# A change to a kernel

A Trainium2 kernel in Tile. Each change is traced through the code before it is run; then its result is given, and at the end why.

## The inputs

From the reference program:

~~~python
D_MODEL = 2048
BATCH = 1
SEQ = 256
DEPTH = 2
MIX_WIDTH = D_MODEL
GLA_HEADS = 8
GLA_DV = (MIX_WIDTH // 2) // GLA_HEADS
GLA_DK = GLA_DV // 2
GLA_GATE_RANK = 16
GLA_GATE_TAU = 16.0
GLA_CHUNK = 64
SB_HEADS = 8
SB_DH = (MIX_WIDTH // 2) // SB_HEADS
SB_BLOCK = 128
D_FF = 4 * D_MODEL
EPS = 1e-6
COL_SIZES = (
    GLA_HEADS * GLA_DK,
    GLA_HEADS * GLA_DK,
    GLA_HEADS * GLA_DV,
    GLA_HEADS * GLA_DV,
    GLA_GATE_RANK,
    SB_HEADS * SB_DH,
    SB_HEADS * SB_DH,
    SB_HEADS * SB_DH,
)
D_IN = sum(COL_SIZES)
COL_SPLITS = tuple(int(v) for v in np.cumsum(COL_SIZES)[:-1])
kernel_name = "hybrid_gla_stickbreaking_parallel_heads"
_drawn_inputs = setup_inputs
def setup_inputs(seed: int = 0) -> dict:
    key = jax.random.key(seed)
    ks = jax.random.split(key, 16)
    f32 = jnp.float32
    nrm = lambda k, shape, s: jax.random.normal(k, shape, f32) * s
    gain = lambda k, shape: 1.0 + 0.02 * jax.random.normal(k, shape, f32)
    return {
        "x": jax.random.normal(ks[0], (BATCH, SEQ, D_MODEL), f32),
        "attn_norm": gain(ks[1], (DEPTH, D_MODEL)),
        "w_in": nrm(ks[2], (DEPTH, D_MODEL, D_IN), D_MODEL ** -0.5),
        "w_gate_up": nrm(ks[3], (DEPTH, GLA_GATE_RANK, GLA_HEADS * GLA_DK), GLA_GATE_RANK ** -0.5),
        "b_gate": nrm(ks[4], (DEPTH, GLA_HEADS * GLA_DK), 0.1),
        "gla_out_norm": gain(ks[5], (DEPTH, GLA_DV)),
        "sb_q_norm": gain(ks[6], (DEPTH, SB_DH)),
        "sb_k_norm": gain(ks[7], (DEPTH, SB_DH)),
        "sb_out_norm": gain(ks[8], (DEPTH, SB_DH)),
        "w_o": nrm(ks[9], (DEPTH, MIX_WIDTH, D_MODEL), MIX_WIDTH ** -0.5),
        "mlp_norm": gain(ks[10], (DEPTH, D_MODEL)),
        "w_up": nrm(ks[11], (DEPTH, D_MODEL, D_FF), D_MODEL ** -0.5),
        "w_down": nrm(ks[12], (DEPTH, D_FF, D_MODEL), D_FF ** -0.5),
    }
def setup_inputs(seed=0):
    import zlib
    import numpy as np
    out = dict(_drawn_inputs(seed))
    spreads = {}
    factors = {'b_gate': 2.973,
     'gla_out_norm': 6.064,
     'sb_q_norm': 7.746,
     'sb_k_norm': 8.0,
     'sb_out_norm': 3.82}
    for name, (base, spread) in spreads.items():
        noise = np.random.default_rng([zlib.crc32(name.encode()), seed]).standard_normal(out[name].shape)
        drawn = base * np.exp(spread * noise) if base else spread * noise
        out[name] = __import__('jax').numpy.asarray(drawn.astype(out[name].dtype))
    for name, factor in factors.items():
        out[name] = (out[name] * factor).astype(out[name].dtype)
    return out
~~~

## The kernel

This version passes the check below. Parts that the changes do not touch are left out, as marked.

~~~python
import heapq
import math
from contextlib import ExitStack, nullcontext
import concourse.bass as bass
import concourse.tile as tile
from concourse import mybir
from concourse._compat import with_exitstack
from concourse.masks import make_identity
F32 = mybir.dt.float32
F32R = mybir.dt.float32r
BF16 = mybir.dt.bfloat16
AF = mybir.ActivationFunctionType
ALU = mybir.AluOpType
AX = mybir.AxisListType
P = 128
EPS = 1e-6
WARM0, WARM1 = 8, 6
DEPTH = 2
D = 2048
T = 256
NT = T // P
# ... lines 22 to 24 left out
DK = 64
DV = 128
CHUNK = 64
RANK = 16
GATE_TAU = 16.0
NEG = -1e30
C_GQ, C_GK, C_GV, C_GG = 0, 512, 1024, 2048
C_LR = 3072
C_SQ, C_SK, C_SV = 3088, 4112, 5136
class Plan:
    GAP = 0.06
    class Piece:
        def __init__(self, engine, length, fn, deps, lag):
            self.engine, self.length, self.fn, self.lag = engine, length, fn, lag
            self.deps = deps
            self.users = []
            for d in deps:
                d.users.append(self)
    def __init__(self):
        self.pieces = []
    def add(self, engine, length, fn, *deps, lag=0.0):
        flat = []
        for d in deps:
            flat.extend(d if isinstance(d, (list, tuple)) else [d])
        self.pieces.append(Plan.Piece(engine, length, fn, [d for d in flat if d], lag))
        return self.pieces[-1]
    def run(self):
        t = 0.0
        for p in self.pieces:
            if p.engine == "PE":
                p.due = t
                t += p.length
# ... lines 57 to 64 stand in the diff
        order, events, count = [], [], 0
        for p in self.pieces:
            if not p.deps:
                events.append((0.0, count, p))
                count += 1
        came = set()
        while events:
            now, _, p = heapq.heappop(events)
            if p is not None:
                if p.engine in ready:
                    heapq.heappush(ready[p.engine], (p.due, count, p))
                else:
                    came.add(p)
                count += 1
            for e in free:
                if free[e] > now + 1e-9:
                    continue
                if e in ready:
                    if not ready[e]:
                        continue
                    p = heapq.heappop(ready[e])[2]
                elif line[e] and line[e][0] in came:
                    p = line[e].pop(0)
# ... lines 88 to 124 left out
):
# ... lines 126 to 131 left out
    cpool = ctx.enter_context(tc.tile_pool(name="const", bufs=1, side="right"))
    xpool = ctx.enter_context(tc.tile_pool(name="resid", bufs=1, side="right"))
    apool = ctx.enter_context(tc.tile_pool(name="acts", bufs=19))
    ppool = ctx.enter_context(tc.tile_pool(name="parts", bufs=4))
    wpool = ctx.enter_context(tc.tile_pool(name="weights", bufs=3, side="right"))
# ... lines 137 to 140 left out
    def open_scope(space, **want):
        if space in scopes:
            scopes.pop(space).close()
        es = scopes[space] = ExitStack()
        for key, bufs in want.items():
            pools[key] = es.enter_context(
                tc.tile_pool(name=nm(key), bufs=bufs, reuse_waits="tile")
            )
    ctx.callback(lambda: scopes.pop("sbuf").close())
    def act_tile(dt, shape=(P, 4, T)):
        return apool.tile(list(shape), dt, tag="act", name=nm("act"))
    bpool = ctx.enter_context(
        tc.tile_pool(name="banks", bufs=1, space=PSUM, reuse_waits="tile")
    )
    turn_of = {"ps": 0, "acc": 0}
    def bank_tile(b, name):
        return bpool.tile([P, 512], F32, tag=f"b{b}", name=nm(name))
    def ps_tile():
        turn_of["ps"] += 1
        return bank_tile(4 + (turn_of["ps"] - 1) % 4, "ps")
    def acc_tile():
        turn_of["acc"] += 1
        b = 2 * ((turn_of["acc"] - 1) % 2)
# ... lines 164 to 170 stand in the diff
    def bank(m):
        return bank_tile((1, 6, 5, 7, 2, 4, 3, 8).index(m), f"m{m}_")
    open_scope("sbuf", att=1)
    def stat(n):
        return spool.tile([P, n], F32, tag=f"st{n}", name=nm("st"))
    def f32(ap):
        return ap.bitcast(F32)
    nc.scalar.preload_act_table_set("natural_log_exp_and_others")
    ident = cpool.tile([P, P], F32, name="ident")
    make_identity(nc, ident)
    ident16 = cpool.tile([P, P], BF16, name="ident16")
    mask16 = cpool.tile([P, P], BF16, name="mask16")
    tri = cpool.tile([P, P], F32R, name="tri")
    nones = cpool.tile([P, P], F32R, name="nones")
    gmask = cpool.tile([P, CHUNK], F32, name="gmask")
    reset = cpool.tile([P, T], F32, name="reset")
    kdz = {}
    def new_kdz():
        kdz["t"] = tmp("kdz", [P, 3, 512], bufs=1)
        nc.gpsimd.memset(kdz["t"], 0.0)
    def build_constants():
        nc.vector.tensor_copy(ident16, ident)
        nc.gpsimd.memset(mask16, 0.0)
        nc.gpsimd.affine_select(
            out=mask16, in_=mask16, compare_op=ALU.is_gt, fill=NEG,
            base=0, pattern=[[1, P]], channel_multiplier=-1,
        )
        tri_f, nones_f = tmp("t2", [P, P], bufs=4), tmp("t2", [P, P], bufs=4)
        nc.gpsimd.memset(tri_f, -1.0)
        nc.gpsimd.affine_select(
            out=tri_f, in_=tri_f, compare_op=ALU.is_ge, fill=0.0,
            base=0, pattern=[[-1, P]], channel_multiplier=1,
        )
        nc.vector.tensor_copy(tri, tri_f)
        nc.gpsimd.memset(nones_f, -1.0)
        nc.vector.tensor_copy(nones, nones_f)
        nc.gpsimd.memset(gmask, 1.0)
        for half in range(2):
            nc.gpsimd.affine_select(
                out=gmask[half * CHUNK : (half + 1) * CHUNK, :],
                in_=gmask[half * CHUNK : (half + 1) * CHUNK, :],
                compare_op=ALU.is_ge, fill=0.0,
                base=0, pattern=[[1, CHUNK]], channel_multiplier=-1,
            )
        nc.gpsimd.memset(reset, 1.0)
        nc.gpsimd.memset(
            reset.rearrange("p (n c) -> p n c", c=CHUNK)[:, :, 0:1], 0.0
        )
        new_kdz()
    NA = KT * DEPTH
    NB = NA + 4 * DEPTH
    graw = {}
    gcol = [cpool.tile([P, NA], F32, name="gcol_a"), cpool.tile([P, NB], F32, name="gcol_b")]
    cols = {}
    def load_gains(b, srcs):
        r = 0
        graw[b] = tmp("t2", [P, P], bufs=4)[: (NA, NB)[b]]
        for key, src, n in srcs:
            nc.sync.dma_start(
                graw[b][r : r + DEPTH * n, :], src.rearrange("l (k p) -> (l k) p", p=P)
# ... lines 231 to 233 left out
    def turn_gains(b):
        n = (NA, NB)[b]
        pg = ps_tile()
        nc.tensor.transpose(pg[:, :n], graw[b], ident[:n, :n])
        return nc.vector.tensor_copy(gcol[b], pg[:, :n]).ins
    def gain(key, l, k=0):
        b, r0, n = cols[key]
        c = r0 + l * n + k
        return gcol[b][:, c : c + 1]
    wg = cpool.tile([RANK + 1, 512], F32, name="wg")
    def load_gate_up(l):
        nc.sync.dma_start(wg[0:RANK], w_gate_up[l])
        nc.sync.dma_start(wg[RANK : RANK + 1], b_gate[l : l + 1, :])
    gqk = cpool.tile([P, DEPTH], F32, name="gqk")
    def load_small():
        load_gains(1, (
            ("sq", sb_q_norm, 1), ("sk", sb_k_norm, 1), ("mlp", mlp_norm, KT),
# ... lines 251 to 253 left out
    def finish_small():
        turn_gains(1)
        rq, rk = cols["sq"][1], cols["sk"][1]
        nc.vector.scalar_tensor_tensor(
            gqk, gcol[1][:, rq : rq + DEPTH], 1.0 / math.sqrt(DV),
            gcol[1][:, rk : rk + DEPTH], ALU.mult, ALU.mult,
        )
    xb = [xpool.tile([P, NT, 512], F32, name=f"xb{n}") for n in range(4)]
    xv = x.rearrange("b (t p) d -> p (b t) d", p=P)
    ov = out.rearrange("b (t p) d -> p (b t) d", p=P)
    def load_x(n, parts=1):
        w = 512 // parts
        for i in range(parts):
# ... lines 267 to 269 left out
    held = []
# ... lines 271 to 283 left out
    def inv_rms_parts(ss, n, width):
        v, y, t, t2, rr = stat(n), stat(n), stat(n), stat(n), stat(n)
        def mean():
            nc.vector.tensor_scalar(v, ss, 1.0 / width, EPS, ALU.mult, ALU.add)
        def root():
            nc.scalar.activation(y, v, AF.Ln)
            nc.scalar.activation(y, y, AF.Exp, scale=-0.5)
        def step():
            nc.vector.tensor_tensor(t, y, y, ALU.mult)
            nc.vector.scalar_tensor_tensor(t2, t, -0.5, v, ALU.mult, ALU.mult)
            nc.vector.scalar_tensor_tensor(rr, t2, 1.5, y, ALU.add, ALU.mult)
        return rr, (mean, root, step)
    def inv_rms(ss, n, width):
        rr, parts = inv_rms_parts(ss, n, width)
        for part in parts:
            part()
        return rr
    class Operand:
# ... lines 302 to 306 left out
            return self.t[i]
        def parts(self, k):
            t = self.t[k // 2]
# ... lines 310 to 317 stand in the diff
        def sums():
            a11, a21, a12, a22 = (t[:, k, r * P : (r + 1) * P] for k in range(2) for r in range(2))
            e.append(tmp("e", [P, 3, P], bufs=2))
            nc.vector.tensor_tensor(e[0][:, 2, :], a21, a11, ALU.subtract)
            nc.vector.tensor_tensor(a21, a21, a22, ALU.subtract)
            nc.vector.tensor_tensor(e[0][:, 0, :], a11, a21, ALU.subtract)
            nc.vector.tensor_tensor(e[0][:, 1, :], a12, e[0][:, 0, :], ALU.subtract)
        def high():
            if e:
                op.x[i] = tmp(tag, [P, 3, 2, P], F32R, bufs=3)
                todo.append((op.x[i], e[0]))
            todo.append((op.pair(i), t))
            for d, src in todo:
                nc.scalar.activation(d[:, :, 0, :], src, AF.Copy)
        def low():
            for d, src in todo:
                nc.vector.tensor_tensor(d[:, :, 1, :], src, f32(d[:, :, 0, :]), ALU.subtract)
        return sums, high, low
    def operand_parts(op, n, h2, key, l, place):
        i = 2 * n + h2
        got = []
        def turn():
            pt = place()
            for j in range(2):
                for tt in range(NT):
                    c = (2 * h2 + j) * P
                    nc.tensor.transpose(
                        pt[:, j * T + tt * P : j * T + (tt + 1) * P],
                        xb[n][:, tt, c : c + P], ident,
                    )
            got.extend((pt[:, j * T : (j + 1) * T], gain(key, l, 2 * i + j)) for j in range(2))
        def high():
            d = op.pair(i)
            for j, (src, g) in enumerate(got):
                his.append(
                    nc.scalar.activation(d[:, j, 0, :], src, AF.Copy, scale=g).ins
                )
        def low():
# ... lines 356 to 366 left out
    def norm_operand(op, n, key, l, sums=False):
        for h2 in range(2):
            turn, high, low, scaled = operand_parts(op, n, h2, key, l, ps_tile)
# ... lines 370 to 377 left out
        for tt in range(NT):
# ... lines 379 to 390 left out
        for _ in range(n):
            nc.tensor.transpose(pw[:, :P], ident, ident)
    def row_of(col):
        pb = ps_tile()
        for tt in range(NT):
# ... lines 396 to 398 left out
        row = tmp("row", [P, T], bufs=2)
        nc.vector.tensor_copy(row, pb[:, :T])
        return row
    def weight_parts(w2d, r0, c0, kt, width, fine=False, halves=1, order=lambda k: None):
        full = 2048 // kt
        raw = wpool.tile([P, kt, full], F32, tag="raw", name=nm("raw"))
        src = w2d[r0 : r0 + kt * P, c0 : c0 + width].rearrange("(k p) n -> p k n", p=P)
# ... lines 406 to 408 left out
        for s in range(2):
            hk = kt // 2
            hi = ppool.tile([P, hk, full], F32R, tag="whi", name=nm("whi"), bufs=4)
            lo = ppool.tile([P, hk, full], F32R, tag="wlo", name=nm("wlo"), bufs=4)
# ... lines 413 to 420 left out
                    newest["lo"] = nc.vector.tensor_tensor(
                        lo[:, q : q + step, :width], r, f32(h), ALU.subtract
                    ).ins
            yield hi, lo
    def unit(op, w2d, row0, c0, width, groups=(0, 1, 2, 3), hooks={}, fine=0, split=False, order=lambda i, k: None):
        acc = acc_tile()
        ng = len(groups)
        def mm(g, s, j, whi, wlo, tt):
            k = 4 * g + 2 * s + j
            first = g == groups[0] and s == 0 and j == 0
            last = g == groups[-1] and s == 1 and j == 1
# ... lines 432 to 445 left out
        for i, g in enumerate(groups):
            parts = ahead or prep(i)
            if (fine and not ahead) or (split and i == ng - 1):
                parts = list(parts)
# ... lines 450 to 465 left out
    def unit_t(op, w2d, c0):
        acc = acc_tile()
        for g in range(2):
            for s, (whi, wlo) in enumerate(weight_parts(w2d, 8 * g * P, c0, 8, 256)):
                for j in range(4):
                    k = 8 * g + 4 * s + j
                    xh, _ = op.parts(k)
# ... lines 473 to 504 left out
    def sb_qk(acc, c, nh, h0, rst, scale, dst, wait):
# ... lines 506 to 508 left out
        def part(tt):
            nc.scalar.activation(
                nat[:, tt, :w], acc[tt][:, c : c + w], AF.Copy, scale=rst[:, tt : tt + 1]
            )
            head_sums(ss[:, tt * nh : (tt + 1) * nh], nat[:, tt, :w], nh)
# ... lines 514 to 522 left out
        def turn(h):
            pt = ps_tile()
            for j in range(2):
                for tt in range(NT):
                    nc.tensor.transpose(
                        pt[:, j * T + tt * P : j * T + (tt + 1) * P],
                        nat[:, tt, (h + j) * P : (h + j + 1) * P], ident,
# ... lines 530 to 532 left out
            if scale is None:
                nc.vector.tensor_copy(d, s)
            else:
                nc.vector.tensor_scalar(d, s, scale, None, ALU.mult)
        for i, h in enumerate(range(0, nh, 2)):
            after(wait + i, lambda h=h: turn(h))
    def sb_scores(qT, kT, h):
        zA, zB = ps_tile(), ps_tile()
        for j in range(2):
            nc.tensor.matmul(
                zA[:, j * T : (j + 1) * T], kT[:, h + j, 0:P], qT[:, h + j, :],
                start=(j == 0), stop=False, skip_group_check=True,
            )
            nc.tensor.matmul(
                zB[:, j * P : (j + 1) * P], kT[:, h + j, P:T], qT[:, h + j, P:T],
                start=(j == 0), stop=False, skip_group_check=True,
            )
        for j in range(2):
            for o in (zA[:, j * T : j * T + P], zB[:, j * P : (j + 1) * P]):
                nc.tensor.matmul(
                    o, ident16, mask16, start=False, stop=(j == 1), skip_group_check=True
                )
        za, zb = zA, zB[:, :T]
        W = 3 * T
        a = tmp("ha", [P, W], bufs=1)
        nc.scalar.activation(a[:, : 2 * T], za, AF.Abs)
        nc.scalar.activation(a[:, 2 * T :], zb, AF.Abs)
        nc.scalar.activation(a, a, AF.Exp, scale=-1.0)
# ... lines 561 to 563 left out
        sph = tmp("hh", [P, W], F32R, bufs=1)
        spl = tmp("hl", [P, W], F32R, bufs=1)
        nc.scalar.activation(sph, a, AF.Copy)
        nc.vector.tensor_tensor(spl, a, f32(sph), ALU.subtract)
        return za, zb, sph, spl
    def sb_weights(za, zb, sph, spl):
        for part in (spl, sph):
            p0, p1 = part[:, : 2 * T], part[:, 2 * T :]
# ... lines 572 to 575 left out
            ):
                nc.tensor.matmul(
                    o, lhs, rhs, start=False, stop=(part is sph), skip_group_check=True
# ... lines 579 to 596 left out
    def norm_pair(po, o=None):
# ... lines 598 to 616 left out
        for tt in range(NT):
# ... lines 618 to 626 left out
    load_x(0, parts=2)
# ... lines 628 to 631 left out
    for l in range(DEPTH):
# ... lines 633 to 635 left out
        if l == 0:
# ... lines 637 to 648 left out
            after(2, build_constants)
# ... lines 650 to 652 left out
                hT, wl, 0, C_SV, 512, hooks=hooks, fine=1,
                order=lambda i, k: his[4 * i + (3 if i else k)] if i or k else None,
            )
            v = tmp("v4", [P, NT, 512], bufs=2)
            after(3, lambda a=uv, b=v: values(a, b))
        else:
            open_scope("sbuf", att=1)
            new_kdz()
            load_gate_up(l)
            uv = unit(
                hT, wl, 0, C_SV, 512,
                hooks={(0, s): lambda n=2 + s: norm_operand(hT, n, "attn", l) for s in range(2)},
            )
            v = tmp("v4", [P, NT, 512], bufs=2)
            values(uv, v)
        def sb_heads(g, qT, kT, v, first):
            state = {}
            def scores(hp):
                state[hp] = sb_scores(qT, kT, 2 * hp)
                after(3, lambda: weights(hp))
            def weights(hp):
                state[hp] = sb_weights(*state[hp])
                after(1, lambda: outs(hp))
            def outs(hp):
                po = ps_tile()
                for j in range(2):
                    sb_out(po, j, state[hp], v, 2 * hp + j)
                o = norm_pair(po)
                after(3, lambda: to_operand(mixed, 4 + 2 * g + hp, o, gain("so", l)))
            for hp in range(2):
                after(first[hp], lambda hp=hp: scores(hp))
# ... lines 684 to 688 left out
        lr = tmp("lr", [P, NT, RANK], bufs=1)
        for tt in range(NT):
            nc.vector.tensor_scalar(
                lr[:, tt, :], ua[tt][:, :RANK], rst[:, tt : tt + 1], None, ALU.mult
            )
        qT = act_tile(F32)
        sb_qk(ua, RANK, 2, 0, rst, gqk[:, l : l + 1], qT, 5)
        gt = {}
        def gate_rows():
            lrT = tmp("lrT", [RANK + 1, T], bufs=1)
            nc.gpsimd.memset(lrT, 1.0)
            plr = ps_tile()
            for tt in range(NT):
                nc.tensor.transpose(plr[:RANK, tt * P : (tt + 1) * P], lr[:, tt, :], ident)
            nc.vector.tensor_copy(lrT[:RANK, :], plr[:RANK, :T])
            gt["row"] = row_of(rst)
            gt["lrT"] = lrT
        def gates(b):
            if b == 0:
                gt["e"] = [act_tile(F32) for _ in range(3)]
                gt["dec"] = tmp("dec", [P, 4, 4], bufs=1)
            eb, enb, ekd = gt["e"]
            pl = ps_tile()
            for e in range(2):
                ee = 2 * b + e
                nc.tensor.matmul(
                    pl[:, e * T : (e + 1) * T], wg[:, ee * P : (ee + 1) * P], gt["lrT"],
                    start=(e == 0), stop=True, skip_group_check=True,
                )
            a = tmp("t2", [P, 512], bufs=4)
            nc.scalar.activation(a, pl, AF.Abs)
            nc.scalar.activation(a, a, AF.Exp, scale=-1.0)
            nc.scalar.activation(a, a, AF.Ln, bias=1.0)
            nc.vector.scalar_tensor_tensor(a, pl, 0.0, a, ALU.min, ALU.subtract)
            bc = tmp("t2", [P, 512], bufs=4)
            for e in range(2):
                es = slice(e * T, (e + 1) * T)
                nc.vector.tensor_tensor_scan(
                    bc[:, es], reset, a[:, es], 0.0, ALU.mult, ALU.add
                )
            bs = slice(2 * b, 2 * b + 2)
            def fl(t):
                return t[:, bs, :].rearrange("p e t -> p (e t)")
            nc.scalar.activation(fl(eb), bc, AF.Exp, scale=1.0 / GATE_TAU)
            nc.scalar.activation(fl(enb), bc, AF.Exp, scale=-1.0 / GATE_TAU)
            bc3 = bc.rearrange("p (n c) -> p n c", c=CHUNK)
            nc.vector.tensor_tensor(
                a.rearrange("p (n c) -> p n c", c=CHUNK),
                bc3[:, :, CHUNK - 1 : CHUNK].to_broadcast([P, 8, CHUNK]), bc3, ALU.subtract,
            )
            nc.scalar.activation(fl(ekd), a, AF.Exp, scale=1.0 / GATE_TAU)
            nc.gpsimd.tensor_copy(
                gt["dec"][:, bs, :],
                eb[:, bs, :].rearrange("p e (n c) -> p e n c", c=CHUNK)[:, :, :, CHUNK - 1],
            )
            rb = gt["row"].unsqueeze(1).to_broadcast([P, 2, T])
            for t in (eb, enb, ekd):
                nc.gpsimd.tensor_tensor(t[:, bs, :], t[:, bs, :], rb, ALU.mult)
# ... lines 747 to 762 left out
        dec = gt["dec"]
        qz = []
        for b in range(2):
# ... lines 766 to 769 left out
            for half in range(2):
                ps = slice(half * DK, (half + 1) * DK)
                nc.vector.scalar_tensor_tensor(
                    z[ps, :, half, :], t[ps], DK ** -0.5,
                    eb[ps, 2 * b : 2 * b + 2, :], ALU.mult, ALU.mult,
                )
            qz.append(z)
        ke, kd = act_tile(F32), act_tile(F32)
        for b in range(2):
            t = join(unit_t(hT, wl, C_GK + b * 256))
            bs = slice(2 * b, 2 * b + 2)
            nc.vector.tensor_tensor(ke[:, bs, :], t, enb[:, bs, :], ALU.mult)
            nc.vector.tensor_tensor(kd[:, bs, :], t, ekd[:, bs, :], ALU.mult)
        def turn_k(tt):
            pk = ps_tile()
            for e in range(4):
                nc.tensor.transpose(
                    pk[:, e * P : (e + 1) * P], kd[:, e, tt * P : (tt + 1) * P], ident
                )
            for half in range(2 - tt):
                ps = slice(half * CHUNK, (half + 1) * CHUNK)
                nc.vector.tensor_copy(kdz["t"][ps, 2 * tt + half, :], pk[ps, :])
        for tt in range(NT):
            after(1 + tt, lambda tt=tt: turn_k(tt))
        ons = {}
        def gla_pair(e, v, vc):
# ... lines 796 to 816 stand in the diff
                ps = slice(half * CHUNK, (half + 1) * CHUNK)
                sl = slice(n * CHUNK, (n + 1) * CHUNK)
                nc.tensor.matmul(
                    psc[ps, tt * P : (tt + 1) * P], ke[:, e, sl],
                    qz[e // 2][:, e % 2, :, sl],
                    start=(tt == 0), stop=True, skip_group_check=True,
                )
            sc = tmp("t2", [P, 512], bufs=4)
            sc3 = sc.rearrange("p (b c) -> p b c", c=P)
            for half in range(2):
                ps = slice(half * CHUNK, (half + 1) * CHUNK)
                off = slice((1 - half) * CHUNK, (2 - half) * CHUNK)
                nc.gpsimd.memset(sc3[ps, :, off], 0.0)
                nc.vector.tensor_tensor(
                    sc3[ps, :, ps],
                    psc[ps, : 4 * CHUNK].rearrange("p (b c) -> p b c", c=CHUNK),
                    gmask[ps, :].unsqueeze(1).to_broadcast([CHUNK, 4, CHUNK]), ALU.mult,
                )
# ... lines 835 to 860 stand in the diff
        for g in range(2):
            v = values(unit(hT, wl, 0, C_GV + g * 512, 512), tmp("v4", [P, NT, 512], bufs=2))
            for hp in range(2):
                after(1 + 3 * hp, lambda e=2 * g + hp, v=v, c=hp * 2 * P: gla_pair(e, v, c))
        ug = unit(hT, wl, 0, C_GG, 512)
        assert not held
        open_scope("sbuf", mlp=1)
        hm = Operand()
        ssq = new_ssq()
        ssq2 = new_ssq()
# ... lines 871 to 876 stand in the diff
        def vector(dst, a, b, *deps, op=ALU.add):
            return add("DVE", V1, lambda: combine(dst(), a(), b(), op), *deps)
        units = [("g", 0, 0), ("o", 0, 0), ("o", 0, 1)]
        units += [(k, q, n2) for q in range(4) for k in ("up", "down") for n2 in range(2)]
        def pair_order(u):
            if units[u][0] != "o":
                return range(8), {j for j in range(8) if fast(j)}
            if units[u][2] == 0:
                return (4, 5, 6, 7, 0, 1, 2, 3), {0, 1}
# ... lines 886 to 898 stand in the diff
            tot = stat(NT)
            rr, (mean, root, step) = inv_rms_parts(tot, NT, D)
            def total():
                nc.vector.tensor_reduce(tot, ss, AX.X, ALU.add)
                mean()
            a = add("DVE", 0.3, total, sq)
            b = add("ACT", 0.6, root, a)
            return rr, add("DVE", 0.4, step, b)
        def made(f, got, tag_fast, first):
            box = []
            def part(k):
                if not box:
                    box.extend(f())
                box[k]()
            e = first
            if tag_fast:
                e = add("DVE", 1.25, lambda: part(0), first)
            b = add("ACT", A1 * (2 if tag_fast else 1), lambda: part(1), e)
            return add("DVE", 1.1 if tag_fast else V1, lambda: part(2), b)
        def turned(n, h2, m, op, key, ll, sums=False):
            turn, high, low, scaled = operand_parts(op, n, h2, key, ll, lambda: bank(m))
            i = 2 * n + h2
            a = add("PE", 4 * TR, turn, x_done[n], free[m])
# ... lines 922 to 930 left out
        def weights(u, i):
            kind, q, n2 = units[u]
            if kind == "g":
                src = wl[4 * i * P : (4 * i + 4) * P, C_GG + 512 : C_GG + 1024]
            elif kind == "o":
                src = w_o[l][2 * i * P : (2 * i + 2) * P, n2 * 1024 : (n2 + 1) * 1024]
            elif kind == "up":
                c0 = q * 2048 + n2 * 1024
                src = w_up[l][2 * i * P : (2 * i + 2) * P, c0 : c0 + 1024]
            else:
                r0 = q * 2048 + 2 * i * P
                src = w_down[l][r0 : r0 + 2 * P, n2 * 1024 : (n2 + 1) * 1024]
            return src.rearrange("(k p) n -> p k n", p=P)
        def load(u, i):
            box = []
            x = len(raws)
            def fn():
                if x % 4 == 0:
                    box.append(tmp("raw2", [P, 2, 1024], bufs=1))
                else:
                    box.append(wpool.tile([P, 2, 1024], F32, tag="raw", name=nm("raw")))
                dst = box[0]
                if units[u][0] == "g":
                    dst = dst.rearrange("p k (c n) -> p (k c) n", c=2)
                nc.sync.dma_start(dst, weights(u, i))
            readers = []
# ... lines 957 to 983 stand in the diff
        def steps(u, j, is_fast, r, ld, readers):
            kind, q, _ = units[u]
            op = {"g": hT_now, "o": mixed, "up": hm, "down": up.get(q)}[kind]
            def blk(k, tt, j=j):
                sl = slice(tt * P, (tt + 1) * P)
                return lambda: (op.t[j][:, k, 0, sl], op.t[j][:, k, 1, sl])
            if kind == "g":
                for s in range(2):
                    yield parts(
                        lambda s=s: r()[:, s, :].rearrange("p (c n) -> p c n", c=2),
                        readers, ld,
                    ), [(m, [(blk(k, tt, 2 * j + s), k) for k in range(2)])
                        for tt, m in enumerate((1, 6))]
# ... lines 997 to 1002 stand in the diff
                        lambda c=c: r()[:, :, c * 512 : (c + 1) * 512], readers, ld
                    ), [(m, [(blk(k, tt), k) for k in range(2)]) for tt, m in enumerate(ms)]
                return
            box = {}
            def row(k):
# ... lines 1008 to 1010 left out
            def first():
                box["13"] = tmp("ts", [P, 2, 512], bufs=1)
                ends = r().rearrange("p k (c n) -> p (k c) n", c=2)[:, ::3, :]
                combine(box["13"], ends, b12().unsqueeze(1).to_broadcast([P, 2, 512]))
            def fourth():
                box["4"] = tmp("t4", [P, 512], bufs=1)
                combine(box["4"], b12(), r()[:, 1, :512])
            t13 = add("DVE", V2, first, ld, sums13[-1] if sums13 else [])
            t2 = vector(b12, lambda: box["13"][:, 0, :], lambda: r()[:, 1, 512:], t13)
            t4 = add("DVE", V1, fourth, t2, sums4[-1] if sums4 else [])
            readers.extend((t13, t2, t4))
            sums13.append([])
            sums4.append([])
            yield parts(lambda: row(1), readers, ld), [
                (2, [(blk(1, 0), 0)]), (3, [(ext(1), 1)]),
# ... lines 1026 to 1035 left out
        def product(m, blocks, box, begin, end):
            if begin:
                banks[m] = bank(m)
            for i, (a, c) in enumerate(blocks):
                ah, al = a()
                h, lo = box["h"][:, c], box["l"][:, c]
# ... lines 1042 to 1047 left out
        def down_tail(u):
            kind, q, n2 = units[u]
            end = kind == "down" and q == 3 and l + 1 == DEPTH
# ... lines 1051 to 1076 left out
            def half(c, p):
# ... lines 1078 to 1086 left out
        def up_tail(u):
# ... lines 1088 to 1104 left out
            def half(h, p):
                box["r", h] = []
                for tt, m in enumerate(((2, 4), (3, 8))[h]):
# ... lines 1108 to 1110 left out
                    def relu(tt=tt):
                        nc.scalar.activation(
                            box[h][:, tt, :], box[h][:, tt, :], AF.Relu,
                            scale=rr[:, tt : tt + 1],
                        )
                    box["r", h].append(add("ACT", A1, relu, a, rr_done))
            def turn(h):
                _, q, n2 = units[u]
# ... lines 1119 to 1148 left out
        def gate(g):
# ... lines 1150 to 1169 left out
            for hp in range(2):
# ... lines 1171 to 1190 left out
                def high(e=e, box=box):
# ... lines 1192 to 1194 left out
                def low(e=e, box=box):
# ... lines 1196 to 1204 left out
        def turn_gated():
            g, cost, turn, a, m, e, high, low, scaled, box = turns.pop(0)
# ... lines 1207 to 1211 left out
            else:
                b = add("ACT", A1, high, p)
                done["o", 0, e] = add("DVE", 0.7, low, b)
                free[m] = [b, done["o", 0, e]]
        def gate_copies(g, src, ready):
            def copy(tt):
                if tt == 0:
                    gates_t[g] = act_tile(F32, (P, NT, 512))
                nc.scalar.activation(
                    gates_t[g][:, tt, :], src(tt), AF.Copy, scale=rst[:, tt : tt + 1]
                )
            for tt in range(NT):
                gate_done[g, tt] = add(
                    "ACT", A1, lambda tt=tt: copy(tt), ready(tt), gate_done.get((g, 0))
                )
            gate(g)
        def g_tail(p):
            gate_copies(1, lambda tt: banks[(1, 6)[tt]], lambda tt: p[(1, 6)[tt]])
            for tt, m in enumerate((1, 6)):
                free[m] = [gate_done[1, tt]]
        for m in (5, 7, 1, 6, 2, 4, 3, 8):
            free[m] = []
# ... lines 1234 to 1240 stand in the diff
                tails[u] = (up_tail if kind == "up" else down_tail)(u)
            begun, p, k = set(), {}, 0
            lasts = [j for j in order if j in quick][-1]
# ... lines 1244 to 1265 stand in the diff
                        turn_gated()
                    if k < 2 and was and was[0] == "up":
                        tails[u - 1][2](k)
                    if k < 2 and was == ("o", 0, 0) or was == ("o", 0, 1) and k < 2:
                        n = 2 * was[2] + k
                        for h2 in range(2):
                            done["up", 0, 2 * n + h2] = turned(
                                n, h2, ((5, 7), (1, 6))[k][h2], hm, "mlp", l, sums=True
                            )
                    if u + 1 == len(units) and k < 2 and l + 1 < DEPTH:
# ... lines 1276 to 1282 stand in the diff
            if kind == "g":
                g_tail(p)
            if kind == "o" and n2 == 1:
                rr, rr_done = norm_end([squares(n, ssq) for n in range(4)], ssq)
        if l + 1 < DEPTH:
            st["rst"], _ = norm_end([squares(n, ssq2) for n in range(4)], ssq2)
        with tc.manual_schedule(engines=MANUAL):
# ... lines 1290 to 1295 left out
def build(shapes):
# ... lines 1297 to 1301 left out
    for name in _INS:
        shape, dtype = shapes[name]
        args.append(
            nc.dram_tensor(
# ... lines 1306 to 1308 left out
    for i, (shape, dtype) in enumerate(_OUTS):
        dt = _mybir.dt.from_np(_np.dtype(dtype))
        args.append(nc.dram_tensor(f"out_{i}_dram", shape, dt, kind="ExternalOutput").ap())
# ... lines 1312 to 1321 left out
~~~

## The check

Each version is built for the chip and then run in the instruction-level simulator with its race detector on. The run must end, and the outputs must be finite and agree with the reference within bounds. A version can fail by a data race, a semaphore race, a deadlock, NaN or inf, wrong values, a read of memory that it has not written, or a refusal by the build. The simulator fills memory that was never written with NaN and refuses most reads of bytes that still belong to an earlier tile. Tile gives a tile its slot at its first write; tiles of one tag take their slots in the order in which the code first writes them, while other ready work may be reordered; a deadlock over slots is found when the kernel is built.

## Change 1, to the kernel above

~~~diff
--- before.py
+++ after.py
@@ -57,8 +57,8 @@
         for p in reversed(self.pieces):
             if p.engine != "PE":
                 p.due = min([u.due for u in p.users], default=t) - p.length - p.lag - self.GAP
-        line = {e: [p for p in self.pieces if p.engine == e] for e in ("PE", "SP")}
-        free = dict.fromkeys(("PE", "SP", "DVE", "ACT"), 0.0)
+        line = {e: [p for p in self.pieces if p.engine == e] for e in ("PE", "SP", "POOL")}
+        free = dict.fromkeys(("PE", "SP", "POOL", "DVE", "ACT"), 0.0)
         left = {p: len(p.deps) for p in self.pieces}
         at = dict.fromkeys(self.pieces, 0.0)
         ready = {"DVE": [], "ACT": []}
@@ -164,7 +164,10 @@
         return [bank_tile(b, "acc"), bank_tile(b + 1, "acc")]
     ATT = ("v4", "lr", "lrT", "ha", "hh", "hl", "hA", "on", "dec", "S", "kdz", "row", "bc")
     MLP = ("whi5", "wlo5", "sxh", "sx", "ts", "t4", "raw2")
-    MANUAL = {mybir.EngineType.PE, mybir.EngineType.DVE, mybir.EngineType.Activation}
+    MANUAL = {
+        mybir.EngineType.PE, mybir.EngineType.DVE, mybir.EngineType.Activation,
+        mybir.EngineType.Pool,
+    }
     def tmp(tag, shape, dt=F32, bufs=2):
         pool = pools["att"] if tag in ATT else pools["mlp"] if tag in MLP else tpool
         return pool.tile(list(shape), dt, tag=tag, name=nm(tag), bufs=bufs)
@@ -310,8 +313,9 @@
             return t[:, k % 2, 0, :], t[:, k % 2, 1, :]
         def both(self, k):
             return self.t[k // 2][:, k % 2].rearrange("p a t -> p (a t)")
+    KINDS = "DFPFFDFP"
     def fast(i):
-        return i in (1, 3, 5)
+        return KINDS[i] == "F"
     def forms(op, i, t, tag):
         e = []
         todo = []
@@ -796,21 +800,20 @@
             pu = ps_tile()
             S = tmp("S", [P, 3, P], bufs=3)
             for n in range(3):
-                u = pu[:, n * P : (n + 1) * P]
                 for half in range(2):
                     ps = slice(half * DK, (half + 1) * DK)
                     nc.tensor.matmul(
-                        u[ps, :], kdz["t"][:, n, e * P + half * DK : e * P + (half + 1) * DK],
+                        pu[ps, n * P : (n + 1) * P],
+                        kdz["t"][:, n, e * P + half * DK : e * P + (half + 1) * DK],
                         v[:, n // 2, vc + half * P : vc + (half + 1) * P],
                         start=(n == 0), stop=True, skip_group_check=True,
                     )
-                if n == 0:
-                    nc.vector.tensor_copy(S[:, 0, :], u)
-                else:
-                    nc.vector.scalar_tensor_tensor(
-                        S[:, n, :], S[:, n - 1, :], dec[:, e, n : n + 1], u,
-                        ALU.mult, ALU.add,
-                    )
+            nc.vector.tensor_copy(S[:, 0, :], pu[:, :P])
+            for n in range(1, 3):
+                nc.vector.scalar_tensor_tensor(
+                    S[:, n, :], S[:, n - 1, :], dec[:, e, n : n + 1],
+                    pu[:, n * P : (n + 1) * P], ALU.mult, ALU.add,
+                )
             psc = ps_tile()
             for n in range(4):
                 tt, half = divmod(n, 2)
@@ -835,26 +838,22 @@
             after(2, lambda: gla_out(e, v, vc, S, sc))
         def gla_out(e, v, vc, S, sc):
             po = ps_tile()
-            first = True
-            for j in range(2):
-                for tt in range(NT):
-                    o = po[:, (2 * j + tt) * P : (2 * j + tt + 1) * P]
-                    nc.tensor.matmul(
-                        o, sc[:, (2 * tt + j) * P : (2 * tt + j + 1) * P],
-                        v[:, tt, vc + j * P : vc + (j + 1) * P],
-                        start=first, stop=False, skip_group_check=True,
-                    )
-                    first = False
-                    for half in range(2):
-                        n = 2 * tt + half
-                        if n == 0:
-                            continue
-                        c0 = n * CHUNK
-                        ps = slice(half * CHUNK, (half + 1) * CHUNK)
-                        nc.tensor.matmul(
-                            o[ps, :], qz[e // 2][:, e % 2, j, c0 : c0 + CHUNK], S[:, n - 1, :],
-                            start=False, stop=(half == 1), skip_group_check=True,
-                        )
+            def block(j, tt):
+                return po[:, (2 * j + tt) * P : (2 * j + tt + 1) * P]
+            for i, (tt, j) in enumerate((tt, j) for tt in range(NT) for j in range(2)):
+                nc.tensor.matmul(
+                    block(j, tt), sc[:, (2 * tt + j) * P : (2 * tt + j + 1) * P],
+                    v[:, tt, vc + j * P : vc + (j + 1) * P],
+                    start=(i == 0), stop=False, skip_group_check=True,
+                )
+            for n, j in ((1, 0), (2, 0), (1, 1), (2, 1), (3, 0), (3, 1)):
+                tt, half = divmod(n, 2)
+                ps = slice(half * CHUNK, (half + 1) * CHUNK)
+                nc.tensor.matmul(
+                    block(j, tt)[ps, :],
+                    qz[e // 2][:, e % 2, j, n * CHUNK : (n + 1) * CHUNK], S[:, n - 1, :],
+                    start=False, stop=(half == 1), skip_group_check=True,
+                )
             if e % 2 == 0:
                 ons["t", e // 2] = act_tile(F32, (P, 2, 512))
             ons[e] = norm_pair(po, ons["t", e // 2][:, e % 2, :])
@@ -871,6 +870,7 @@
         plan = Plan()
         add = plan.add
         MM, TR, V2, V1, A2, A1 = 0.227, 0.108, 1.15, 0.61, 1.0, 0.55
+        ADD, ADD_LAG = 1.3, 4.5
         RING, RAWS = 5, 4
         def combine(dst, a, b, op=ALU.add):
             nc.vector.tensor_tensor(dst, a, b, op)
@@ -886,13 +886,12 @@
             return (4, 5, 6, 0, 7, 1, 2, 3), {0, 1}
         banks = {}
         free = {}
-        whi, wlo, raws = [], [], []
+        used, raws = [], []
         up, done = {}, {}
         x_done = {}
         for _ in range(RING):
             p = add("PE", 12 * MM, None)
-            whi.append([p])
-            wlo.append([p])
+            used.append([p])
         def squares(n, ss):
             return add("ACT", 2 * A1, lambda: norm_squares(n, ss), x_done[n])
         def norm_end(sq, ss):
@@ -957,27 +956,33 @@
             piece = add("SP", 2.9, fn, raws[x - RAWS] if x >= RAWS else [], lag=4.6)
             raws.append(readers)
             return (lambda: box[0]), piece, readers
-        def parts(src, readers, deps, n=2):
+        def parts(src, readers, deps, n=2, again=None):
             box = {}
-            i = len(whi)
+            i = len(used)
             def part(tag):
                 if i % RING == 0:
                     return tmp(tag + "5", [P, 2, 512], F32R, bufs=1)
                 return ppool.tile([P, 2, 512], F32R, tag=tag, name=nm(tag), bufs=RING - 1)
             def high():
-                box["h"] = part("whi")
+                box["h"], box["l"] = part("whi"), part("wlo")
                 nc.scalar.activation(box["h"][:, :n], src(), AF.Copy)
             def low():
-                box["l"] = part("wlo")
                 nc.vector.tensor_tensor(
                     box["l"][:, :n], src(), f32(box["h"][:, :n]), ALU.subtract
                 )
-            h = add("ACT", A2 if n == 2 else A1, high, deps, whi[i - RING], last.get("h"))
-            lo = add("DVE", V2 if n == 2 else V1, low, h, wlo[i - RING], last.get("l"))
-            last.update(h=h, l=lo)
-            whi.append([lo])
-            wlo.append([])
-            readers.extend((h, lo))
+            def negated():
+                nc.scalar.activation(box["l"], f32(box["h"]), AF.Copy, scale=-1.0)
+            def added():
+                nc.gpsimd.dma_start(box["l"], again, accum_op=ALU.add)
+            h = add("ACT", A2 if n == 2 else A1, high, deps, used[i - RING], last.get("h"))
+            last["h"] = h
+            readers.append(h)
+            if again is None:
+                lo = add("DVE", V2 if n == 2 else V1, low, h)
+                readers.append(lo)
+            else:
+                lo = add("POOL", ADD, added, add("ACT", A2, negated, h), lag=ADD_LAG)
+            used.append([lo])
             return box, h, lo
         last = {}
         sums13, sums4 = [], []
@@ -997,6 +1002,17 @@
                 return
             def ext(i):
                 return lambda: (op.x[j][:, i, 0, :], op.x[j][:, i, 1, :])
+            if kind != "o" and KINDS[j] == "D":
+                src = weights(u, j)
+                for k in range(2):
+                    yield parts(
+                        lambda k=k: r()[:, k, :].rearrange("p (c n) -> p c n", c=2),
+                        readers, ld, again=src[:, k, :].rearrange("p (c n) -> p c n", c=2),
+                    ), [
+                        (m, [(blk(k, tt), c)])
+                        for c, ms in enumerate(((2, 4), (3, 8))) for tt, m in enumerate(ms)
+                    ]
+                return
             if not is_fast:
                 for c, ms in ((0, (2, 4)), (1, (3, 8))):
                     yield parts(
@@ -1234,7 +1250,7 @@
         hT_now, hT = hT, Operand()
         rr = rr_done = None
         gates_t, gate_done, turns, tails = {}, {}, [], {}
-        gate_copies(0, lambda tt: ug[tt], lambda tt: whi[RING - 1][0])
+        gate_copies(0, lambda tt: ug[tt], lambda tt: used[RING - 1][0])
         for u, (kind, q, n2) in enumerate(units):
             order, quick = pair_order(u)
             if kind != "g":
@@ -1244,22 +1260,23 @@
             for j in range(4) if kind == "g" else order:
                 final = j == (3 if kind == "g" else order[-1])
                 r, ld, readers = load(u, j)
-                for (box, h, lo), prods in steps(u, j, j in quick, r, ld, readers):
+                pieces = list(steps(u, j, j in quick, r, ld, readers))
+                for x, ((box, h, lo), prods) in enumerate(pieces):
                     ready = done.get((kind, q, j))
+                    rest = {m for _, later in pieces[x + 1 :] for m, _ in later}
                     for m, blocks in prods:
                         begin = m not in begun
-                        if kind == "g":
-                            end = final and k == 7
+                        if kind == "g" or m in (2, 4, 3, 8):
+                            end = final and m not in rest
                         else:
-                            end = final if m in (2, 4, 3, 8) else j == lasts
+                            end = j == lasts
                         begun.add(m)
                         p[m] = add(
                             "PE", 3 * MM * len(blocks),
                             lambda a=(m, blocks, box, begin, end): product(*a),
                             h, lo, ready, free[m] if begin else [],
                         )
-                    whi[-1].append(p[m])
-                    wlo[-1].append(p[m])
+                        used[-1].append(p[m])
                     was = units[u - 1] if u else None
                     if kind == "g" and k == 4 or kind == "o" and n2 == 0 and k == 5:
                         turn_gated()
@@ -1276,7 +1293,10 @@
                         for h2 in range(2):
                             turned(k, h2, ((5, 7), (1, 6))[k][h2], hT, "attn", l + 1)
                     if final and kind != "g":
-                        tails[u][1](k % 2, p)
+                        now = {m for m, _ in prods} - rest
+                        for c, m in enumerate((2, 3)):
+                            if m in now:
+                                tails[u][1](c, p)
                     k += 1
                 if j == lasts and kind != "g":
                     tails[u][0](p)
~~~

### Trace

1. The diff, hunk by hunk.
 - `Plan.run`: `line` and `free` gain "POOL", an in-order line.
 - `MANUAL` gains `EngineType.Pool`.
 - `fast(i)`: from `i in (1, 3, 5)` to `KINDS[i] == "F"` with `KINDS = "DFPFFDFP"`.
 - `gla_pair`: the state matmuls into `pu` come first, then the DVE copy and two scans into `S`.
 - `gla_out`: the ten matmuls into `po` are reordered.
 - Constants `ADD, ADD_LAG`; `whi`/`wlo` lists merge into `used`.
 - `parts`: both tiles are made in `high`; an optional path writes `wlo` by ACT negation and an accumulating Pool DMA.
 - `steps`: a "D" branch with two pieces of shape [P, 2, 512].
 - `gate_copies(0, ...)` waits on `used[RING - 1][0]`.
 - Main loop: `pieces = list(steps(...))`, `rest`, new `end`, `used[-1].append`, tail calls by `now`.

2. Plan lines. "POOL" is in `line` and `free` and absent from `ready`, so it follows the `elif line[e] and line[e][0] in came` path, as SP does. The adds are issued in piece order and each depends only on its own `negated`. The part of `run` after that is left out. Nothing printed goes wrong here.

3. `gla_pair`. For n = 0, half 0 writes `pu[0:64, 0:128]` with start, and half 1 writes `pu[64:128, 0:128]` with start. The PSUM page of the Trainium skill says that a start clears the bits of the whole bank on the quadrants written. The halves occupy quadrants 0-1 and 2-3, so neither clears the other's. n = 1 and n = 2 write columns 128:256 and 256:384 with clear bits and overwrite. The copy reads `pu[:, :P]`, and the scans read `pu[:, P:2P]` and `pu[:, 2P:3P]`, the same values as before. Closed by `start=(n == 0)`.

4. `gla_out`. Enumeration gives (tt,j) = (0,0), (0,1), (1,0), (1,1); only i = 0 has start, over 128 partitions, so all four quadrants are cleared once. The other three blocks have disjoint columns and overwrite. The second list is (1,0), (2,0), (1,1), (2,1), (3,0), (3,1): n = 1, 2, 3 for each j, which is the old set. n = 1 gives tt 0 and partitions 64:128; n = 2 gives tt 1 and 0:64; n = 3 gives tt 1 and 64:128. All six come after the base matmul of their block and add. Closed by `start=False` on that loop.

5. The D path. `src[:, k, :]` of a [P, 2, 1024] weight view is [P, 1024], rearranged to [P, 2, 512], matching `box["l"]`. `negated` writes all of `box["l"]` from `box["h"]` before the DMA reads it for accumulation. The DMA page states that accumulate and cast belong to GpSimd DMAs, and that an fp32r destination counts as a cast; this DMA is issued from `nc.gpsimd`. Whether cast and accumulate combine, the Trainium skill does not say. The result is w - hi, as in `low`. The products depend on `lo`, the Pool piece. No failure is shown by the printed lines.

6. `end` and tails. For "g", final j = 3: the first piece has `rest = {1, 6}`, so `end` is false; the second has an empty `rest`, so both end. For a plain pair, piece 0 covers banks 2, 4 and piece 1 covers 3, 8: `now` is {2, 4}, then {3, 8}, giving `tails[u][1](0, p)` and then (1, p). The closing pair is j = 3 for the "o" orders, which is outside their quick set {0, 1}. If the others run `range(8)`, it is j = 7, a "P". Each half is called once.

7. `used[-1]` under `list(steps(...))`. Formerly the generator was advanced one piece at a time, so `whi[-1]` was the current piece. Now every `parts` call of the pair runs first. For a two-piece pair with indices 10 and 11, the products of piece 10 go into `used[11]`, and `used[10]` holds only its `lo`. `high` of piece 15 then has no planned dependency on the products of piece 10. Is that a race? The tiles come from pools, and Tile waits for a slot's old accessors before a new first write, so memory stays ordered. The cost is that the plan may put a `high` on ACT ahead of work that the product it physically waits for needs. That is a possible slot deadlock that depends on the plan's order, not a certain one.

8. `KINDS` and `fast`. F stands at indices 1, 3, 4, 6: four fast pairs where there were three. Who stores their sums? In `forms`, `high` does, for a pair that has sums: `op.x[i] = tmp(tag, [P, 3, 2, P], F32R, bufs=3)`. That line is untouched. One tag has three slots, which fitted 1, 3, 5 exactly.

9. Does any operand keep all four tiles live? `hm` is built with `turned(n, h2, ..., hm, "mlp", l, sums=True)` for n = 0..3 and h2 = 0, 1, so i = 0..7. `ext(i)` reads `op.x[j]` with op = `hm` for kind "up". `units` has "up" for q = 0..3 and n2 = 0, 1, eight units, and `pair_order` gives each the quick set `{j for j in range(8) if fast(j)}` = {1, 3, 4, 6}. Each "up" unit therefore reads `hm.x[1]`, `hm.x[3]`, `hm.x[4]` and `hm.x[6]`, and `hm.x[1]` is last read in unit ("up", 3, 1).

10. Could the fourth tile find another slot? The line that chooses the tag is left out. `MLP` names two candidates, "sxh" and "sx", and `forms` takes one `tag` per call. Unless one operand's tiles were divided over both tags, its fourth tile has no slot. First writes are in code order: x[1], x[3], x[4] take the three slots and x[6] comes fourth. Its first write, the ACT copy in `high`, waits for a release of x[1], x[3] or x[4]. Each of those is released only after its products of unit ("up", 3, 1). PE is in `MANUAL` and keeps its line, so those products come after the j = 6 products of ("up", 0, 0), which read `hm.x[6]`. The cycle is closed: write of x[6], release of an earlier x, last up unit, first up unit's j = 6, write of x[6].

11. Could the cycle be met as a stale read instead? A tile gets its slot at its first write and waits for the old one's accessors, so no bytes are overwritten early. The slot wait can never be met, and such a cycle is found at build time.

12. Other users. The `up[q]` operands are read by both "down" units of q, n2 = 0 and 1, with the same four indices, and meet the same shortage. `mixed` uses only {0, 1} and fits.

13. Weighing. The attention reorders, the tails and the D shapes hold up. Step 7 is a possible deadlock. Step 10 holds for every schedule: four long-lived tiles on a tag with `bufs=3`. An undocumented limit on the accumulate DMA could refuse the build first, but nothing printed supports that. The forecast is a deadlock over slots, found by the build.

Verdict before the run: it deadlocks (chance of passing: 9 in 100).

### Result

The version deadlocked.

~~~text
DeadlockException: Deadlock detected!
Tile raw2_788_3976 (needed by I-3977, InstDMACopy from kernel.py::954) is waiting for a slot of tag 'raw2' of pool 'mlp_516' (bufs=1); all of that tag's slots are held by raw2_721_3675.
Tile raw_794_3996 (needed by I-3997, InstDMACopy from kernel.py::954) is waiting for a slot of tag 'raw' of pool 'weights' (bufs=3); all of that tag's slots are held by raw_745_3788, raw_768_3869, raw_772_3897.
Tile sxh_781_3944 (needed by I-3946, InstActivation from kernel.py::335) is waiting for a slot of tag 'sxh' of pool 'mlp_516' (bufs=3); all of that tag's slots are held by sxh_677_3464, sxh_681_3479, sxh_760_3843.
If the tiles on a line above must be live at the same time, raise bufs= for their tag or give some of them another tag.
  line 1339, in kernel: nc = build({n: (arrays[f"in_{n}_dram"].shape, arrays[f"in_{n}_dram"].dtype) for n in _INS})
  line 1332, in build: with tile.TileContext(nc) as tc:
~~~

## Trying a fix

Step 10 found it: sxh_781_3944 waits while sxh_677_3464, sxh_681_3479 and sxh_760_3843 hold all three slots. `KINDS` set it off; three F pairs fit without more space. Step 7's slip is mended too: each product must be recorded under its own piece in `used`.

~~~diff
--- before.py
+++ after.py
@@ -314,5 +314,5 @@
         def both(self, k):
             return self.t[k // 2][:, k % 2].rearrange("p a t -> p (a t)")
-    KINDS = "DFPFFDFP"
+    KINDS = "DPPFFDFP"
     def fast(i):
         return KINDS[i] == "F"
@@ -1277,5 +1277,5 @@
                             h, lo, ready, free[m] if begin else [],
                         )
-                        used[-1].append(p[m])
+                        used[x - len(pieces)].append(p[m])
                     was = units[u - 1] if u else None
                     if kind == "g" and k == 4 or kind == "o" and n2 == 0 and k == 5:
~~~

F now stands at 3, 4 and 6, so an operand stores three sums in three slots, and only x[3] of `hm` is made during the last "o" unit. Pair 1 becomes plain; both D pairs stay. `x - len(pieces)` picks the piece's own list, so the plan waits for the right products. No space is added. The remaining risk is that the new order meets another slot wait, or that the accumulating DMA is refused or gives wrong values. Chance of passing: 66 in 100.

The patched version passed the check.

The patched version passed in the simulator; it was not run on a chip. The pass confirms that three F pairs fit the slots, which cures the slot fault. It gives up one of the four F pairs, index 1; both D pairs stay. Raising `bufs` in `forms` to 4 could keep all four F pairs, if the 3072 more bytes a partition for each tag used fit. "three F pairs fit without more space" leaned on the earlier pass; the sizes of left-out tiles were not known. No run tested the `used` line alone, so step 7's fault is not proven.

## Why change 1 failed

The rule that decides the case comes from the message: tiles of one tag that are live at the same time need that many slots. Before the change `fast` gave three indices, 1, 3 and 5, and `forms` asked for `bufs=3`, so the count met the slots exactly. After it `fast` gives four, 1, 3, 4 and 6, and every "up" unit reads all four sums of `hm`. Nothing ties `KINDS` to that number. The `raw` and `raw2` waits are likely downstream, as the weight readers could not proceed.

On a chip. The build stops while the instructions are being ordered, so no program exists and nothing reaches a chip.

The trace in hindsight. The forecast was right. Step 10 decided it, with the live range from step 9. Step 10 rested on a left-out line for the tag; the message bears it out, since the waiter and all three holders carry `sxh`, though it does not give their indices. Steps 1 and 3 call the two `nc.vector.scalar_tensor_tensor` instructions of `gla_pair` scans; they are elementwise, and the values that step 3 gives for them stand. Step 6 hedged with "If the others run `range(8)`", though `return range(8)` is printed. Step 12's shortage on `up[q]` was not reached; the same count of F pairs covers it. Step 7's possible second fault is not named by the message, as no `whi` or `wlo` tile waits; the patched version mends that line too, so the run does not show whether it would have failed. Step 5 doubted whether cast and accumulate combine; the failing build did not settle that, and the patched version, which keeps both D pairs, passed the check with that DMA in it.

To carry over. When a change alters which indices take a special path, count the tiles that path keeps live across all later units and compare that with the `bufs` of their tag, even where the allocating line is untouched.
